# A change to a kernel

A Trainium2 kernel in raw Bass. Each change is traced through the code before it is run; then its result is given, and at the end why.

## The inputs

From the reference program:

~~~python
D_MODEL = 1024
BATCH = 1
SEQ = 256
DEPTH = 4
N_MIXERS = 3
EPS = 1e-6
N_GLA = (DEPTH + 2) // 3
N_SGU = (DEPTH + 1) // 3
N_FOX = DEPTH // 3
GLA_HEADS = 4
GLA_DK = D_MODEL // (2 * GLA_HEADS)
GLA_DV = D_MODEL // GLA_HEADS
GLA_KD = GLA_HEADS * GLA_DK
GLA_VD = GLA_HEADS * GLA_DV
GLA_RANK = 16
GLA_NORMALIZER = 16.0
GLA_CHUNK = 64
GLA_IN = 2 * GLA_KD + 2 * GLA_VD + GLA_RANK
SGU_WIDTH = D_MODEL
SGU_GROUPS = 4
SGU_GDIM = SGU_WIDTH // SGU_GROUPS
SGU_CHUNK = 128
SGU_IN = 3 * SGU_WIDTH
FOX_HEADS = 16
FOX_DH = 64
FOX_AD = FOX_HEADS * FOX_DH
FOX_BLOCK = 128
FOX_IN = 4 * FOX_AD + FOX_HEADS
FORGET_BIAS_INIT = 2.0
DEPTH_2 = 1
D_CONV = D_MODEL
CONV_WIDTH = 3
HEAD_DIM = 64
HEADS_PER_GROUP = 8
DILATED_GROUPS = ((128, 1), (512, 4), (2048, 16))
N_ATTN_HEADS = HEADS_PER_GROUP * len(DILATED_GROUPS)
D_ATTN = N_ATTN_HEADS * HEAD_DIM
D_ATTN_OUT = HEADS_PER_GROUP * HEAD_DIM
BLOCK = 128
ROT_DIM = HEAD_DIM // 4
ROPE_THETA = 500000.0
PEER_HEADS = 8
def setup_inputs(seed=0):
    out = dict(first_inputs(seed))
    for name, value in second_inputs(seed + 1).items():
        if name != "x":
            out[name + "_2"] = value
    return out
def setup_inputs(seed=0):
    import zlib
    import numpy as np
    out = dict(_drawn_inputs(seed))
    spreads = {}
    factors = {'fox_b_f': 2.865,
     'norm_mix_2': 15.166,
     'gate_bias_2': 33.517,
     'norm_ffn_2': 112.72,
     'final_norm_2': 185.467,
     'peer_w_query_2': 2.916,
     'peer_sub_keys_2': 2.883,
     'peer_down_2': 3.521,
     'peer_up_2': 2.864,
     'w_attn_out_2': 4.625}
    for name, (base, spread) in spreads.items():
        noise = np.random.default_rng([zlib.crc32(name.encode()), seed]).standard_normal(out[name].shape)
        drawn = base * np.exp(spread * noise) if base else spread * noise
        out[name] = __import__('jax').numpy.asarray(drawn.astype(out[name].dtype))
    for name, factor in factors.items():
        out[name] = (out[name] * factor).astype(out[name].dtype)
    return out
~~~

## The kernel

This version passes the check below. Parts that the changes do not touch are left out, as marked.

~~~python
from contextlib import ExitStack
import numpy as np
import concourse.bass as bass
from concourse import mybir
F32 = mybir.dt.float32
I32 = mybir.dt.int32
U32 = mybir.dt.uint32
ALU = mybir.AluOpType
ACT = mybir.ActivationFunctionType
X = mybir.AxisListType.X
ds = bass.ds
P = 128
T = 2
D = 1024
KC = D // P
N = 512
EPS = 1e-6
DEPTH = 4
GH, DK, DV = 4, 128, 256
RANK = 16
LEVELS = 7
SG = 4
AH, DH = 16, 64
NG, GHD = 3, 8
ROT = 8
PH, TOPK, NK = 8, 16, 128
SLOTS = 8
MAGIC = 1.5 * 2.0 ** 23
TWO_PI = (6.28125, 1.9340515136718750e-3, 1.2556659146e-6)
PI_SAFE = 3.1415925
BLOCKS = {}
# ... lines 32 to 35 left out
    BLOCKS[_name] = _at
    _at += _n
CONV_COLS = [D, 2 * D, D + N, 2 * D + N, 0, N]
GATE_COLS = [3 * D + 4608 + i * N for i in range(4)]
# ... lines 40 to 42 left out
    ident = np.eye(P, dtype=np.float32)
# ... lines 44 to 62 left out
def build(nc, A, out, stop=99):
    with ExitStack() as ctx:
        def sb(name, shape, dt=F32):
            return ctx.enter_context(nc.sbuf_tensor(name, shape, dt))
        sems = {}
        def S(name):
            if name not in sems:
                sems[name] = ctx.enter_context(nc.semaphore(name))
            return sems[name]
        ring = sb("ring", [P, 2, KC * N])
        mring = sb("mring", [P, 4, D])
        acc = sb("acc", [P, 3 * D])
        x = sb("x", [P, T, D])
        hT = sb("hT", [P, KC, T * P])
        gateb = sb("gateb", [P, 2, D])
# ... lines 78 to 84 left out
        ident = sb("ident", [P, P])
# ... lines 86 to 120 left out
        ppos = sb("ppos", [P, TOPK], U32)
        pab = sb("pab", [P, 2, TOPK], U32)
        pabf = sb("pabf", [P, 2, TOPK])
        psel = sb("psel", [P, 2, TOPK])
        pidf = sb("pidf", [P, TOPK])
        idx = sb("idx", [P, 2, TOPK], U32)
        pex = gpost[:, 0:32].rearrange("p (a b) -> p a b", a=2)
        pa = gpost[:, 32:64].rearrange("p (a b) -> p a b", a=2)
        pcoef = gpost[:, 64:96].rearrange("p (a b) -> p a b", a=2)
        psm = gpost[:, 96:98].rearrange("p (a b) -> p a b", a=2)
        sqf = gpost[:, 100:100 + 2 * T]
        bank = [ctx.enter_context(nc.psum_tensor(f"bank{i}", [P, N], F32)) for i in range(8)]
        def at(off, *shape):
            size = int(np.prod(shape))
            v = big[:, off:off + size]
            if len(shape) == 2:
                return v.rearrange("p (a b) -> p a b", b=shape[1])
            if len(shape) == 3:
                return v.rearrange("p (a b c) -> p a b c", b=shape[1], c=shape[2])
            if len(shape) == 4:
                return v.rearrange("p (a b c d) -> p a b c d", b=shape[1], c=shape[2], d=shape[3])
            return v
# ... lines 143 to 149 left out
        Q = [at(W0 + 3 * D + i * D, GH * T * P) for i in (0, 1)]
        K = [at(W0 + 5 * D + i * D, GH * T * P) for i in (0, 1)]
        Dd = [at(W0 + 7 * D + i * D, GH * T * P) for i in (0, 1)]
        AT = at(W0 + 9 * D, T, GH * P)
        AX = at(W0 + 10 * D, GH, P)
# ... lines 155 to 159 left out
        WF = 8 * D + 2 * T * AH * (DH + 2)
# ... lines 161 to 164 left out
        QO, KO, VO, GC, GA = 0, 1536, 3072, 4608, 5632
# ... lines 166 to 175 left out
        def bufs(n):
            return fox_bufs if n < 4 else hyb_bufs
        pk = at(2 * D, 2 * P)
        pk2 = at(2 * D + 256, 2 * P)
        cand = at(2 * D + 512, TOPK, TOPK)
        cand2 = at(2 * D + 768, TOPK * TOPK)
        hot = at(3 * D, 2, TOPK, TOPK)
        diag = ghead[:, 0:4 * P].rearrange("p (s n) -> p s n", n=P)
        zero = ghead[:, 4 * P:5 * P]
        qq = at(0, T, 2 * D)
        u = at(4 * D, T, D)
        pqT = at(6 * D, 2 * PH, T * P)
        skT = at(10 * D, 2 * PH, P)
        skr = at(12 * D, 2 * PH, P)
        sc = at(14 * D, T, 2 * D)
        up = at(6 * D, SLOTS, D)
        dn = ring[:, :, :].rearrange("p a n -> p (a n)").rearrange("p (s d) -> p s d", d=D)
        block = ctx.enter_context(nc.Block())
        CONSTS = 10 + SG + T + 2
        LINKS, BEST = 20, 11
        ORDER = {}
        def orderer(eng, name):
            ORDER[name] = 0
            def link(ins, wait=True):
                ORDER[name] += 1
                ins.then_inc(S(name), 1)
                if wait:
                    eng.wait_ge(S(name), ORDER[name])
            return link
        NORMS = ["norm0", "head0", "post0", "norm1", "ln", "post1", "norm2", "qk", "post2", "norm3", "head3",
                 "post3", "mix", "ffn", "final"]
        def nth(tag):
            return NORMS.index(tag) + 1
        @block.sync
        def _(sp):
            def load(dst, src, sem):
                sp.dma_start(dst, src).then_inc(S(sem), 16)
# ... lines 213 to 218 left out
            def src_of(w, col):
                return w.rearrange("(k p) n -> p k n", p=P)[:, :, ds(col, N)]
            def put(slot, src):
                sp.dma_start(ring[:, slot, :].rearrange("p (k n) -> p k n", n=src.shape[2]), src) \
                    .then_inc(S(f"w_landed{slot}"), 16)
            def stream(name, n, w):
                b0 = BLOCKS[name]
                start = 1 if b0 == 0 else 0
                def pair(i):
                    for slot in range(2):
                        sp.wait_ge(S("proj_done1"), b0 + 2 * i + slot - 1)
                        put(slot, src_of(w, i * (2 * N) + slot * N))
                if n // 2 - start > 1:
                    with sp.Fori(start, n // 2) as i:
                        pair(i)
                elif n // 2 - start == 1:
                    pair(start)
            def one(b, src):
                sp.wait_ge(S("proj_done1"), b - 1)
                put(b % 2, src)
# ... lines 239 to 298 left out
            one(BLOCKS["conv"], src_of(A["w_conv_out_2"][0], 0))
            one(BLOCKS["conv"] + 1, src_of(A["w_conv_out_2"][0], N))
            one(BLOCKS["attn"], A["w_attn_out_2"][0].rearrange("(k p) n -> p k n", p=P))
            stream("hyb_out", 2, A["w_out_2"][0])
            if stop < 6:
                return
            stream("query", 4, A["peer_w_query_2"][0])
            sp.wait_ge(S("merged"), 1)
            load(skr, A["peer_sub_keys_2"][0].rearrange("h c k d -> k (h c) d"), "sk_in")
            if stop < 7:
                return
            for t in range(T):
                sp.wait_ge(S("out_ready"), t + 1)
                sp.dma_start(out[0, t * P:(t + 1) * P, :], at(t * D, D)).then_inc(S("out_stored"), 16)
            sp.wait_ge(S("out_stored"), 16 * T)
        @block.gpsimd
        def _(pool):
            link = orderer(pool, "pool_order")
            link(nc.gpsimd.memset(ones[:, :], 1.0), wait=False)
            nc.gpsimd.memset(alT[:, :], 1.0).then_inc(S("ones_set"), 1)
            def modulation(L):
                if L:
                    pool.wait_ge(S("mod_read"), L)
                link(nc.gpsimd.memset(acc[:, :], 0.0))
                pool.dma_start(acc[0:1, :], A["b_mod"][L:L + 1, :]).then_inc(S("acc_init"), 16)
                if L:
                    pool.wait_ge(S("mod_ready"), L)
                pool.dma_start(gpost[:, :], A["norm_post_g"][L:L + 1, :].to_broadcast([P, D])) \
                    .then_inc(S("gpost_in"), 16)
                w = A["w_mod"][L].rearrange("(p k) n -> p k n", k=KC)
                for third in range(3):
                    def four(i, first=False):
                        for q in range(4):
                            if not first:
                                pool.wait_ge(S("mod_sum"), (L * 3 + third) * KC + 4 * i + q - 3)
                            pool.dma_start(mring[:, q, :],
                                           w[:, ds(4 * i + q, 1), third * D:(third + 1) * D]
                                           .rearrange("p a n -> p (a n)")) \
                                .then_inc(S(f"mod_landed{q}"), 16)
                    for i in range(2):
                        four(i, first=(L == 0 and third == 0 and i == 0))
            modulation(0)
            if stop < 1:
                return
            for L in range(1, DEPTH):
                if stop < L:
                    return
                modulation(L)
            if stop < 7:
                return
            for t in range(T):
                def two_heads(i):
                    for half in range(2):
                        h = i * 2 + half + t * PH
                        pool.wait_ge(S("idx_ready"), h + 1)
                        for kind, buf, tab in (("dn", dn, "peer_down_2"), ("up", up, "peer_up_2")):
                            for e in range(TOPK):
                                s = e % SLOTS
                                use = h * 2 + e // SLOTS
                                pool.wait_ge(S(f"{kind}_used{s}"), use + 1)
                                pool.nop(nofuse=True)
                                pool.indirect_dma_start(
                                    out=buf[:, s, :], out_offset=None, in_=A[tab][0],
                                    in_offset=bass.IndirectOffsetOnAxis(ap=idx[:, half, e:e + 1], axis=0)
                                ).then_inc(S(f"{kind}_landed{s}"), 16)
                with pool.Fori(0, PH // 2) as i:
                    two_heads(i)
        @block.tensor
        def _(pe):
            mm, tr = nc.tensor.matmul, nc.tensor.transpose
            def transpose_in(src, tag, chunks=KC, banks=(2, 3, 4, 5)):
                for k in range(chunks):
                    for t in range(T):
                        last = tr(bank[banks[k // 2]][:, (k % 2) * 256 + t * P:(k % 2) * 256 + (t + 1) * P],
                                  src(t, k), ident[:, :])
                    if k % 2:
                        last.then_inc(S(tag), 1)
            def half_block(b, slot, t, rhs=None):
                if t == 0:
                    pe.wait_ge(S(f"w_landed{slot}"), (b - slot) * 8 + 16)
                pe.wait_ge(S(f"evac{t}"), b + 1)
                for k in range(KC):
                    last = mm(bank[t][:, :], hT[:, k, t * P:(t + 1) * P], ring[:, slot, k * N:(k + 1) * N],
                              start=(k == 0), stop=(k == KC - 1))
                last.then_inc(S(f"proj_done{t}"), 1)
            def block_products(b, slot):
                for t in range(T):
                    half_block(b, slot, t)
            def one_block(b):
                block_products(b, b % 2)
            def project(name, n):
                b0 = BLOCKS[name]
                def pair(i):
                    for slot in range(2):
                        block_products(b0 + 2 * i + slot, slot)
                if n > 2:
                    with pe.Fori(0, n // 2) as i:
                        pair(i)
                else:
                    pair(0)
            def low_columns(n, tag):
                pe.wait_ge(S("wlow_in"), 7 * 16)
                for t in range(T):
                    for k in range(KC):
                        last = mm(bank[6][:, t * RANK:(t + 1) * RANK], hT[:, k, t * P:(t + 1) * P],
                                  wlow[:, n, k, :], start=(k == 0), stop=(k == KC - 1))
                last.then_inc(S(tag), 1)
            def mod_reduce(L):
                pe.wait_ge(S("mod_sum"), L * 3 * KC + 2 * KC)
                for j in range(2 * KC):
                    last = mm(bank[2][:, j:j + 1], acc[:, j * P:(j + 1) * P], ones[:, 0:1], start=True, stop=True)
                last.then_inc(S("mod_cols"), 1)
            def gate_reduce(L):
                pe.wait_ge(S("mod_sum"), (L + 1) * 3 * KC)
                for i in range(2):
                    last = mm(bank[3 + i][:, :], ones[:, :], acc[:, 2 * D + i * N:2 * D + (i + 1) * N],
                              start=True, stop=True)
                last.then_inc(S("mod_read"), 1)
            def quads(first, count, q, k, v, kd, between):
                def transposed(n, src, bk):
                    for h in range(4):
                        for t in range(T):
                            last = tr(bank[bk + h // 2][0:kd, (h % 2) * 256 + t * P:(h % 2) * 256 + (t + 1) * P],
                                      src(n, h, t), ident[:, :])
                    last.then_inc(S("att_T"), 1)
# ... lines 424 to 543 left out
                def between(n):
                    if n < 3:
                        one_block(b0 + 5 + n)
# ... lines 547 to 549 left out
            pe.wait_ge(S("rows_in"), 4 * 16)
            tr(bank[7][:, 0:64], rows[:, :], ident[0:64, 0:64]).then_inc(S("colsT"), 1)
            pe.wait_ge(S("ones_set"), 1)
            pe.wait_ge(S("pool_order"), 1)
# ... lines 554 to 592 left out
            def head(c0):
                return lambda n, h, t: hb[:, t, c0 + (4 * n + h) * DH:c0 + (4 * n + h + 1) * DH]
# ... lines 595 to 612 left out
            for half in (1, 0):
                for t in range(T):
                    if half == 0:
                        pe.wait_ge(S(f"evac{t}"), b + 1)
                    for k in range(4):
                        last = mm(bank[t + 6 * half][:, :], hT[:, k, t * P:(t + 1) * P],
                                  wv[:, k, half * N:(half + 1) * N], start=(k == 0), stop=(k == 3))
                    last.then_inc(S("attn_half") if half else S(f"proj_done{t}"), 1)
            pe.wait_ge(S("merged"), 1)
            transpose_in(lambda t, k: ha[:, t, k * P:(k + 1) * P], "mT")
            pe.wait_ge(S("mT_sb"), 1)
            project("hyb_out", 2)
            if stop < 6:
                return
            pe.wait_ge(S("u_ready"), 1)
            transpose_in(lambda t, k: u[:, t, k * P:(k + 1) * P], "uT")
            pe.wait_ge(S("uT_sb"), 1)
            project("query", 4)
            pe.wait_ge(S("sk_in"), 16)
            for g in range(4):
                for i in range(4):
                    last = tr(bank[2 + g][:, i * P:(i + 1) * P], skr[:, 4 * g + i, :], ident[:, :])
                last.then_inc(S("skT"), 1)
            for t in range(T):
                pe.wait_ge(S(f"evac{t}"), BLOCKS["query"] + 5)
            for r in range(2):
                pe.wait_ge(S("pq_sb"), r + 1)
                transpose_in(lambda t, k: qq[:, t, r * D + k * P:r * D + (k + 1) * P], "pqT")
            pe.wait_ge(S("pq_sb"), 3)
            for t in range(T):
                if t:
                    pe.wait_ge(S("sc_sb"), 1)
                for g in range(4):
                    for i in range(4):
                        hc = 4 * g + i
                        last = mm(bank[2 + g][:, i * P:(i + 1) * P], pqT[:, hc, t * P:(t + 1) * P],
                                  skT[:, hc, :], start=True, stop=True)
                    last.then_inc(S("sc_mm"), 1)
            if stop < 7:
                return
            for t in range(T):
                for i in range(2):
                    mm(bank[2 * t + i][:, :], ident[:, :], x[:, t, i * N:(i + 1) * N], start=True, stop=False,
                       skip_group_check=True)
                def two_heads(i):
                    for half in range(2):
                        h = i * 2 + half + t * PH
                        for e in range(TOPK):
                            s = e % SLOTS
                            pe.wait_ge(S("diag"), h * TOPK + e + 1)
                            pe.wait_ge(S(f"up_landed{s}"), (h * 2 + e // SLOTS + 1) * 16)
                            for c in range(2):
                                last = mm(bank[2 * t + c][:, :], diag[:, e % 4, :], up[:, s, c * N:(c + 1) * N],
                                          start=False, stop=False, skip_group_check=True)
                            last.then_inc(S(f"up_used{s}"), 1)
                with pe.Fori(0, PH // 2) as i:
                    two_heads(i)
# ... lines 670 to 674 left out
        def _(act):
            link = orderer(act, "act_order")
            af = nc.scalar.activation
            def half(b, t, dst):
                act.wait_ge(S(f"proj_done{t}"), b + 1)
                af(dst, bank[t][:, :], ACT.Copy).then_inc(S(f"evac{t}"), 1)
            def evac(b, slot, dst):
                for t in range(T):
                    half(b, t, dst(t))
            def one_block(b, buf, col):
                evac(b, b % 2, lambda t: buf[:, t, col:col + N])
            def project(name, n, dst):
                b0 = BLOCKS[name]
                def pair(i):
                    for slot in range(2):
                        evac(b0 + 2 * i + slot, slot, lambda t: dst[:, t, ds(i * (2 * N) + slot * N, N)])
                if n > 2:
                    with act.Fori(0, n // 2) as i:
                        pair(i)
                else:
                    pair(0)
            def evac_done(b):
                for t in range(T):
                    act.wait_ge(S(f"evac{t}"), b + 1)
            def root(tag, n, width):
                act.wait_ge(S("ssq"), nth(tag))
                link(af(rstd[:, 0:n], ssq[:, 0:n], ACT.Ln, scale=1.0 / width, bias=EPS))
                af(rstd[:, 0:n], rstd[:, 0:n], ACT.Exp, scale=-0.5).then_inc(S("root"), 1)
            def squares(src, tag, wait=True):
                for t in range(T):
                    last = af(xn[:, t, :], src[:, t, :], ACT.Square, accum_out=ssq[:, t:t + 1])
                last.then_inc(S("ssq"), 1)
                root(tag, T, D)
            def quads(first, count, kd, between):
                aqT, akT, aS, aPT = bufs(first)
                def q_in(n):
                    act.wait_ge(S("att_T"), 2 * n + 1)
                    for i in range(2):
                        last = af(aqT[0:kd, 2 * i:2 * i + 2, :].rearrange("p h n -> p (h n)"),
                                  bank[6 + i][0:kd, :], ACT.Copy)
                    last.then_inc(S("att_qT"), 1)
# ... lines 716 to 736 left out
            for L in range(DEPTH):
# ... lines 738 to 777 left out
                elif L == 1:
                    evac_done(b0 + 6)
                    for t in range(T):
                        link(af(g_in[:, t, D:2 * D], g_in[:, t, D:2 * D], ACT.Gelu_apprx_tanh,
                                accum_out=small[:, t:t + 1]), wait=(t == T - 1))
                    act.wait_ge(S("act_order"), ORDER["act_order"])
                    link(af(small[:, 2:4], small[:, 0:2], ACT.Copy, scale=-1.0 / D))
# ... lines 785 to 834 left out
            evac(b, b % 2, lambda t: ha[:, t, D:D + N])
            project("hyb_out", 2, ha[:, :, 2 * D:3 * D])
            if stop < 6:
                return
            act.wait_ge(S("x_ready"), 5)
            squares(x, "ffn")
            project("query", 4, qq)
            for t in range(T):
                for g in range(4):
                    act.wait_ge(S("sc_mm"), 4 * t + g + 1)
                    last = af(sc[:, t, g * N:(g + 1) * N], bank[2 + g][:, :], ACT.Copy)
                last.then_inc(S("sc_sb"), 1)
            if stop < 7:
                return
            for t in range(T):
                def two_heads(i):
                    for half in range(2):
                        h = i * 2 + half + t * PH
                        act.wait_ge(S("choice"), h * LINKS + BEST)
                        af(pex[:, half, :], pbest[:, half, :], ACT.Exp, bias=pneg[:, half, :],
                           accum_out=psm[:, half, :]).then_inc(S("pexp"), 1)
                        act.wait_ge(S(f"dn_used{SLOTS - 1}"), h * 2 + 3)
                        af(pa[:, half, :], pa[:, half, :], ACT.Gelu).then_inc(S("gelu"), 1)
                        act.wait_ge(S("coef"), h + 1)
                        for e in range(TOPK):
                            act.wait_ge(S(f"up_used{(e - 4) % SLOTS}"),
                                        h * 2 + (e - 4) // SLOTS + 2)
                            af(diag[:, e % 4, :], ident[:, :], ACT.Copy, scale=pcoef[:, half, e:e + 1]) \
                                .then_inc(S("diag"), 1)
# ... lines 864 to 873 left out
        def _(dve):
            v = nc.vector
            link = orderer(dve, "dve_order")
            def copy_banks(dst, tag, done, n=4, base=0):
                for i in range(n):
                    dve.wait_ge(S(tag), base + i + 1)
                    last = v.tensor_copy(dst[:, 2 * i:2 * i + 2, :].rearrange("p k n -> p (k n)"), bank[2 + i][:, :])
                last.then_inc(S(done), 1)
# ... lines 882 to 894 left out
            def mod_columns(L):
                dve.wait_ge(S("mod_cols"), L + 1)
                v.tensor_copy(modc[:, L % 2, 0, :], bank[2][:, 0:KC])
                v.scalar_tensor_tensor(out=modc[:, L % 2, 1, :], in0=bank[2][:, KC:2 * KC], scalar=1.0,
                                       in1=cols[:, L * KC:(L + 1) * KC], op0=ALU.add, op1=ALU.mult) \
                    .then_inc(S("mod_cols_sb"), 1)
            def mod_gate(L):
                dve.wait_ge(S("mod_read"), L + 1)
                dve.wait_ge(S("gpost_in"), 16 * (L + 1))
                for i in range(2):
                    last = v.tensor_tensor(gateb[:, L % 2, i * N:(i + 1) * N], bank[3 + i][:, :],
                                           gpost[:, i * N:(i + 1) * N], ALU.mult)
                last.then_inc(S("mod_ready"), 1)
            def root(tag, n, width, scale=None):
                dve.wait_ge(S("ssq"), nth(tag))
                var, y, w = ssq[:, 0:n], rstd[:, 0:n], newton[:, 0:n]
                dve.wait_ge(S("root"), nth(tag))
                v.tensor_scalar(var, var, 1.0 / width, EPS, ALU.mult, ALU.add)
                link(v.tensor_tensor(w, y, y, ALU.mult))
                link(v.tensor_tensor(w, w, var, ALU.mult))
                link(v.tensor_scalar(w, w, -0.5, 1.5, ALU.mult, ALU.add))
                link(v.tensor_tensor(y, y, w, ALU.mult))
                if scale is not None:
                    link(v.tensor_scalar(rstd[:, 0:scale[0]], rstd[:, 0:scale[0]], scale[1], None, ALU.mult))
            def normalize(tag, done):
                root(tag, T, D)
                for t in range(T):
                    last = v.tensor_scalar(xn[:, t, :], x[:, t, :], rstd[:, t:t + 1], None, ALU.mult)
                last.then_inc(S(done), 1)
            def quads(first, count, mask, out_of):
                aqT, akT, aS, aPT = bufs(first)
                kd = DH + 2 if first < 4 else DH
                def k_in(n):
                    dve.wait_ge(S("att_T"), 2 * n + 2)
                    for i in range(2):
                        last = v.tensor_copy(akT[0:kd, 2 * i:2 * i + 2, :].rearrange("p h n -> p (h n)"),
                                             bank[3 + i][0:kd, :])
                    last.then_inc(S("att_kT"), 1)
                k_in(first)
                for i in range(count):
# ... lines 935 to 945 left out
                    link(v.tensor_reduce(nm[:, :, 1:2], aS[:, :, P:3 * P], X, ALU.max))
                    v.tensor_scalar(anm[:, n, :], anm[:, n, :], -1.0, None, ALU.mult).then_inc(S("att_m"), 1)
                    dve.wait_ge(S("att_pt"), 3 * n + 2)
                    v.tensor_copy(aPT[:, 1, :, :].rearrange("p h n -> p (h n)"), bank[3][:, :]).then_inc(S("att_ptv"), 1)
# ... lines 950 to 984 left out
                def halves(a, lv):
                    return a.rearrange("p (n two l) -> p n two l", two=2, l=1 << (lv - 1))
                def exponents(lv):
                    if lv >= 3:
                        dve.wait_ge(S("lvl_qk"), L // 3 * (LEVELS + 1) + lv - 2)
                    size = 1 << (lv - 1)
                    n = GH * T * P // (2 * size)
                    bv, dv = halves(bfl, lv), halves(Dd[lv % 2], lv)
                    ref = bv[:, :, 0, size - 1:size].to_broadcast([P, n, size])
                    v.tensor_tensor(dv[:, :, 1, :], bv[:, :, 1, :], ref, ALU.subtract)
                    v.tensor_tensor(dv[:, :, 0, :], ref, bv[:, :, 0, :], ALU.subtract).then_inc(S("lvl_d"), 1)
                def decayed(lv):
                    dve.wait_ge(S("lvl_e"), L // 3 * (LEVELS + 1) + lv)
                    if lv >= 2:
                        dve.wait_ge(S("lvl"), L // 3 * (LEVELS + 2) + lv - 1)
                    e = halves(Dd[lv % 2], lv)
                    v.tensor_tensor(halves(Q[lv % 2], lv)[:, :, 1, :],
                                    halves(qT.rearrange("p h n -> p (h n)"), lv)[:, :, 1, :], e[:, :, 1, :], ALU.mult)
                    v.tensor_tensor(halves(K[lv % 2], lv)[:, :, 0, :],
                                    halves(kT.rearrange("p h n -> p (h n)"), lv)[:, :, 0, :], e[:, :, 0, :], ALU.mult) \
                        .then_inc(S("lvl_qk"), 1)
# ... lines 1006 to 1065 left out
            def fox():
# ... lines 1067 to 1080 left out
                F = bank[7][:, 0:T * AH].rearrange("p (t h) -> p t h", t=T).unsqueeze(3)
# ... lines 1082 to 1137 left out
            for i, (turn, shift) in enumerate(((0.25, np.pi / 2), (0.0, 0.0))):
# ... lines 1139 to 1145 left out
                link(v.tensor_scalar(r, r, float(shift), None, ALU.add))
                link(v.tensor_scalar(r, r, PI_SAFE, -PI_SAFE, ALU.min, ALU.max), wait=False)
            dve.wait_ge(S("dve_order"), ORDER["dve_order"])
            v.memset(acc[:, 64:65], 0.0).then_inc(S("angles"), 1)
            normalize("mix", "xn")
            for k in range(KC):
# ... lines 1152 to 1155 left out
            for t in range(T):
                dve.wait_ge(S(f"evac{t}"), BLOCKS["qkv"] + 7)
            dve.wait_ge(S("trig"), 1)
            HB = 2 * NG * GHD
# ... lines 1160 to 1170 left out
            link(last)
            v.tensor_scalar(hb[:, :, 0:1536], hb[:, :, 0:1536], DH ** -0.5, None, ALU.mult).then_inc(S("rotated"), 1)
            quads(4, 6, lambda i: 1 + i // 2, lambda i: od[:, :, i // 2, (i % 2) * 256:(i % 2 + 1) * 256])
            for t in range(T):
                dve.wait_ge(S(f"evac{t}"), BLOCKS["gates"] + 1)
            v.tensor_tensor(ha[:, :, D:2 * D], ha[:, :, D:2 * D], ha[:, :, 2 * D:3 * D], ALU.mult) \
                .then_inc(S("z_conv"), 1)
# ... lines 1178 to 1215 left out
            for t in range(T):
                dve.wait_ge(S(f"evac{t}"), BLOCKS["gates"] + 5)
            for t in range(T):
                last = v.tensor_tensor(hb[:, t, GC:GC + 2 * D], hb[:, t, GC:GC + 2 * D],
# ... lines 1220 to 1227 left out
            for t in range(T):
                dve.wait_ge(S(f"evac{t}"), BLOCKS["attn"] + 2)
            dve.wait_ge(S("gates"), 1)
            v.tensor_tensor(ha[:, :, 0:D], ha[:, :, 0:D], hb[:, :, GC:GC + D], ALU.mult)
# ... lines 1232 to 1234 left out
            for t in range(T):
                dve.wait_ge(S(f"evac{t}"), BLOCKS["hyb_out"] + 3)
            v.tensor_tensor(x[:, :, :], x[:, :, :], ha[:, :, 2 * D:3 * D], ALU.add).then_inc(S("x_ready"), 1)
            if stop < 6:
                return
            root("ffn", T, D)
            dve.wait_ge(S("last_rows_in"), 32)
            for t in range(T):
                last = v.scalar_tensor_tensor(out=u[:, t, :], in0=x[:, t, :], scalar=rstd[:, t:t + 1], in1=nffn[:, :],
                                              op0=ALU.mult, op1=ALU.mult)
            last.then_inc(S("u_ready"), 1)
            copy_banks(hT, "uT", "uT_sb")
            for g in range(4):
                dve.wait_ge(S("skT"), g + 1)
                last = v.tensor_copy(skT[:, 4 * g:4 * g + 4, :].rearrange("p i n -> p (i n)"), bank[2 + g][:, :])
            last.then_inc(S("pq_sb"), 1)
            for r in range(2):
                for i in range(4):
                    dve.wait_ge(S("pqT"), 4 * r + i + 1)
                    last = v.tensor_copy(pqT[:, 8 * r + 2 * i:8 * r + 2 * i + 2, :].rearrange("p i n -> p (i n)"),
                                         bank[2 + i][:, :])
                last.then_inc(S("pq_sb"), 1)
            if stop < 7:
                return
            link(v.memset(zero, 0.0), wait=False)
            def best16(vals, pos, src, src2, put):
                dve.nop(nofuse=True)
                for w in range(len(src)):
# ... lines 1263 to 1276 left out
                put(last)
            def choose(h, par):
                n = [0]
                def put(ins):
                    n[0] += 1
                    ins.then_inc(S("choice"), 1)
                    dve.wait_ge(S("choice"), h * LINKS + n[0])
                put(v.tensor_copy(pk, sc.rearrange("p t n -> p (t n)")[:, ds(h * 256, 256)]))
                best16([pv[:, c, :] for c in range(2)], [pix[:, c, :] for c in range(2)],
                       [pk[:, c * P:(c + 1) * P] for c in range(2)], [pk2[:, c * P:(c + 1) * P] for c in range(2)], put)
                v.tensor_copy(pixf[:, :, :], pix[:, :, :])
                put(v.tensor_tensor(cand, pv[:, 0, :].unsqueeze(2).to_broadcast([P, TOPK, TOPK]),
                                    pv[:, 1, :].unsqueeze(1).to_broadcast([P, TOPK, TOPK]), ALU.add))
                best16([pbest[:, par, :]], [ppos[:, :]], [cand.rearrange("p a b -> p (a b)")], [cand2], put)
                put(v.tensor_scalar(pneg[:, par, :], pbest[:, par, 0:1], -1.0, None, ALU.mult))
                assert n[0] == BEST
                v.tensor_single_scalar(pab[:, 0, :], ppos[:, :], 4, ALU.logical_shift_right)
                put(v.tensor_single_scalar(pab[:, 1, :], ppos[:, :], 15, ALU.bitwise_and))
                put(v.tensor_copy(pabf[:, :, :], pab[:, :, :]))
                for c in range(2):
                    put(v.tensor_tensor(hot[:, c, :, :], iota[:, :].unsqueeze(1).to_broadcast([P, TOPK, TOPK]),
                                        pabf[:, c, :].unsqueeze(2).to_broadcast([P, TOPK, TOPK]), ALU.is_equal))
                for c in range(2):
                    put(v.tensor_tensor(hot[:, c, :, :], hot[:, c, :, :],
                                        pixf[:, c, :].unsqueeze(1).to_broadcast([P, TOPK, TOPK]), ALU.mult))
                for c in range(2):
                    put(v.tensor_reduce(psel[:, c, :], hot[:, c, :, :], X, ALU.add))
                put(v.scalar_tensor_tensor(out=pidf[:, :], in0=psel[:, 0, :], scalar=float(NK), in1=psel[:, 1, :],
                                           op0=ALU.mult, op1=ALU.add))
                assert n[0] == LINKS, n[0]
            def publish(h, par):
                v.tensor_copy(idx[:, par, :], pidf[:, :]).then_inc(S("idx_ready"), 1)
            dve.wait_ge(S("sc_sb"), 2)
            for s in range(SLOTS):
                v.memset(dn[:, s, 0:1], 0.0).then_inc(S(f"dn_used{s}"), 1)
                v.memset(up[:, s, 0:1], 0.0).then_inc(S(f"up_used{s}"), 1)
            choose(0, 0)
            publish(0, 0)
            for t in range(T):
                def two_heads(i, final=False):
                    for half in range(2):
                        h = i * 2 + half + t * PH
                        nxt = not (final and half)
                        if nxt:
                            choose(h + 1, 1 - half)
                        for e in range(TOPK):
                            s = e % SLOTS
                            dve.wait_ge(S(f"dn_landed{s}"), (h * 2 + e // SLOTS + 1) * 16)
                            v.tensor_tensor_reduce(out=dn[:, s, :], in0=dn[:, s, :], in1=u[:, t, :], scale=1.0, scalar=0.0,
                                                   op0=ALU.mult, op1=ALU.add, accum_out=pa[:, half, e:e + 1]) \
                                .then_inc(S(f"dn_used{s}"), 1)
                        if nxt:
                            dve.wait_ge(S(f"up_used{SLOTS - 1}"), h * 2 + 1)
                            publish(h + 1, 1 - half)
                        dve.wait_ge(S("pexp"), h + 1)
                        v.reciprocal(psm[:, half, :], psm[:, half, :]).then_inc(S("coef_step"), 1)
                        dve.wait_ge(S("gelu"), h + 1)
                        dve.wait_ge(S("coef_step"), h + 1)
                        v.scalar_tensor_tensor(out=pcoef[:, half, :], in0=pa[:, half, :], scalar=psm[:, half, :],
                                               in1=pex[:, half, :], op0=ALU.mult, op1=ALU.mult).then_inc(S("coef"), 1)
                rounds = PH // 2 - (t == T - 1)
                with dve.Fori(0, rounds) as i:
                    two_heads(i)
                if t == T - 1:
                    two_heads(rounds, final=True)
            for t in range(T):
                dve.wait_ge(S("sq_final"), t + 1)
                last = v.tensor_tensor(ssq[:, t:t + 1], sqf[:, 2 * t:2 * t + 1], sqf[:, 2 * t + 1:2 * t + 2], ALU.add)
            last.then_inc(S("ssq"), 1)
            root("final", T, D)
            for t in range(T):
# ... lines 1348 to 1352 left out
_INS = ["x", "c", "norm_pre_g", "norm_post_g", "w_mod", "b_mod", "gla_w_in", "gla_w_a2", "gla_b_a",
# ... lines 1354 to 1357 left out
def kernel(**inputs):
# ... lines 1359 to 1364 left out
    for name, a in data.items():
        arrays[f"in_{name}"] = a
        views[name] = nc.dram_tensor(f"in_{name}", a.shape, mybir.dt.from_np(a.dtype), kind="ExternalInput").ap()
    out = nc.dram_tensor("out_0", (1, T * P, D), F32, kind="ExternalOutput").ap()
# ... lines 1369 to 1372 left out
~~~

## The check

Each version is built for the chip and then run in the instruction-level simulator with its race detector on. The run must end, and the outputs must be finite and agree with the reference within bounds. A version can fail by a data race, a semaphore race, a deadlock, NaN or inf, wrong values, a read of memory that it has not written, or a refusal by the build. The simulator fills memory that was never written with NaN and refuses most reads of bytes that still belong to an earlier tile. The race detector takes semaphore waits and drains, with what follows from them, as order. Queue order serves between TensorE's matmuls and transposes, except in the row-tile case below; on another engine it does not order a compute instruction's write after an earlier compute instruction's read, whatever the distance. It also counts as data races, when nothing orders them, two engines on one PSUM bank and 32-partition quadrant, reads included; two matmuls from different row tiles of one tiling mode into one bank and quadrant; and two Pool instructions in which different Q7 cores both read or both write the same 16 partitions, the cores being counted from each operand's start partition. A wait on an engine's compute instruction covers its earlier compute instructions. Most reads of SBUF or PSUM bytes last written under another tensor's name are refused, padding included.

## Change 1, to the kernel above

~~~diff
--- before.py
+++ after.py
@@ -124,6 +124,7 @@
         psel = sb("psel", [P, 2, TOPK])
         pidf = sb("pidf", [P, TOPK])
         idx = sb("idx", [P, 2, TOPK], U32)
+        idxu = sb("idxu", [P, 2, TOPK], U32)
         pex = gpost[:, 0:32].rearrange("p (a b) -> p a b", a=2)
         pa = gpost[:, 32:64].rearrange("p (a b) -> p a b", a=2)
         pcoef = gpost[:, 64:96].rearrange("p (a b) -> p a b", a=2)
@@ -182,14 +183,14 @@
         hot = at(3 * D, 2, TOPK, TOPK)
         diag = ghead[:, 0:4 * P].rearrange("p (s n) -> p s n", n=P)
         zero = ghead[:, 4 * P:5 * P]
-        qq = at(0, T, 2 * D)
         u = at(4 * D, T, D)
-        pqT = at(6 * D, 2 * PH, T * P)
+        up = at(6 * D, SLOTS, D)
+        qq = at(6 * D, 2, T, N)
+        pqT = at(8 * D, 2, 4, T * P)
         skT = at(10 * D, 2 * PH, P)
         skr = at(12 * D, 2 * PH, P)
         sc = at(14 * D, T, 2 * D)
-        up = at(6 * D, SLOTS, D)
-        dn = ring[:, :, :].rearrange("p a n -> p (a n)").rearrange("p (s d) -> p s d", d=D)
+        dn = [mring[:, i, :] for i in range(4)] + [acc[:, i * D:(i + 1) * D] for i in range(3)] + [gateb[:, 0, :]]
         block = ctx.enter_context(nc.Block())
         CONSTS = 10 + SG + T + 2
         LINKS, BEST = 20, 11
@@ -346,23 +347,26 @@
                 modulation(L)
             if stop < 7:
                 return
-            for t in range(T):
-                def two_heads(i):
-                    for half in range(2):
-                        h = i * 2 + half + t * PH
-                        pool.wait_ge(S("idx_ready"), h + 1)
-                        for kind, buf, tab in (("dn", dn, "peer_down_2"), ("up", up, "peer_up_2")):
-                            for e in range(TOPK):
-                                s = e % SLOTS
-                                use = h * 2 + e // SLOTS
-                                pool.wait_ge(S(f"{kind}_used{s}"), use + 1)
-                                pool.nop(nofuse=True)
-                                pool.indirect_dma_start(
-                                    out=buf[:, s, :], out_offset=None, in_=A[tab][0],
-                                    in_offset=bass.IndirectOffsetOnAxis(ap=idx[:, half, e:e + 1], axis=0)
-                                ).then_inc(S(f"{kind}_landed{s}"), 16)
-                with pool.Fori(0, PH // 2) as i:
-                    two_heads(i)
+            def gather(h, par, kind, tab, index):
+                pool.wait_ge(S(f"{kind}_picks"), h + 1)
+                for e in range(TOPK):
+                    s = e % SLOTS
+                    pool.wait_ge(S(f"{kind}_used{s}"), h * 2 + e // SLOTS + 1)
+                    pool.nop(nofuse=True)
+                    pool.indirect_dma_start(
+                        out=dn[s] if kind == "dn" else up[:, s, :], out_offset=None, in_=A[tab][0],
+                        in_offset=bass.IndirectOffsetOnAxis(ap=index[:, par, e:e + 1], axis=0)
+                    ).then_inc(S(f"{kind}_landed{s}"), 16)
+            def two_heads(h, final=False):
+                for half in range(2):
+                    if not (final and half):
+                        gather(h + half + 1, 1 - half, "dn", "peer_down_2", idx)
+                    gather(h + half, half, "up", "peer_up_2", idxu)
+            gather(0, 0, "dn", "peer_down_2", idx)
+            pool.wait_ge(S("sc_sb"), 4)
+            with pool.Fori(0, PH - 1) as i:
+                two_heads(i * 2)
+            two_heads(2 * PH - 2, final=True)
         @block.tensor
         def _(pe):
             mm, tr = nc.tensor.matmul, nc.tensor.transpose
@@ -627,27 +631,29 @@
             pe.wait_ge(S("u_ready"), 1)
             transpose_in(lambda t, k: u[:, t, k * P:(k + 1) * P], "uT")
             pe.wait_ge(S("uT_sb"), 1)
-            project("query", 4)
             pe.wait_ge(S("sk_in"), 16)
             for g in range(4):
                 for i in range(4):
                     last = tr(bank[2 + g][:, i * P:(i + 1) * P], skr[:, 4 * g + i, :], ident[:, :])
                 last.then_inc(S("skT"), 1)
-            for t in range(T):
-                pe.wait_ge(S(f"evac{t}"), BLOCKS["query"] + 5)
-            for r in range(2):
-                pe.wait_ge(S("pq_sb"), r + 1)
-                transpose_in(lambda t, k: qq[:, t, r * D + k * P:r * D + (k + 1) * P], "pqT")
-            pe.wait_ge(S("pq_sb"), 3)
-            for t in range(T):
-                if t:
-                    pe.wait_ge(S("sc_sb"), 1)
-                for g in range(4):
+            for b in range(4):
+                one_block(BLOCKS["query"] + b)
+                for t in range(T):
+                    pe.wait_ge(S(f"evac{t}"), BLOCKS["query"] + b + 2)
+                pe.wait_ge(S("pq_sb"), b + 1)
+                for i in range(4):
+                    for t in range(T):
+                        last = tr(bank[6 + i // 2][:, (i % 2) * 256 + t * P:(i % 2) * 256 + (t + 1) * P],
+                                  qq[:, b % 2, t, i * P:(i + 1) * P], ident[:, :])
+                last.then_inc(S("pqT"), 1)
+                pe.wait_ge(S("pq_sb"), b + 2)
+                if b:
+                    pe.wait_ge(S("sc_sb"), b)
+                for t in range(T):
                     for i in range(4):
-                        hc = 4 * g + i
-                        last = mm(bank[2 + g][:, i * P:(i + 1) * P], pqT[:, hc, t * P:(t + 1) * P],
-                                  skT[:, hc, :], start=True, stop=True)
-                    last.then_inc(S("sc_mm"), 1)
+                        last = mm(bank[4 + t][:, i * P:(i + 1) * P], pqT[:, b % 2, i, t * P:(t + 1) * P],
+                                  skT[:, 4 * b + i, :], start=True, stop=True)
+                last.then_inc(S("sc_mm"), 1)
             if stop < 7:
                 return
             for t in range(T):
@@ -838,11 +844,20 @@
                 return
             act.wait_ge(S("x_ready"), 5)
             squares(x, "ffn")
-            project("query", 4, qq)
-            for t in range(T):
-                for g in range(4):
-                    act.wait_ge(S("sc_mm"), 4 * t + g + 1)
-                    last = af(sc[:, t, g * N:(g + 1) * N], bank[2 + g][:, :], ACT.Copy)
+            for g in range(4):
+                act.wait_ge(S("skT"), g + 1)
+                last = af(skT[:, 4 * g:4 * g + 4, :].rearrange("p i n -> p (i n)"), bank[2 + g][:, :], ACT.Copy)
+            last.then_inc(S("pq_sb"), 1)
+            for b in range(4):
+                evac(BLOCKS["query"] + b, b % 2, lambda t: qq[:, b % 2, t, :])
+                act.wait_ge(S("pqT"), b + 1)
+                for i in range(2):
+                    last = af(pqT[:, b % 2, 2 * i:2 * i + 2, :].rearrange("p i n -> p (i n)"), bank[6 + i][:, :],
+                              ACT.Copy)
+                last.then_inc(S("pq_sb"), 1)
+                act.wait_ge(S("sc_mm"), b + 1)
+                for t in range(T):
+                    last = af(sc[:, t, b * N:(b + 1) * N], bank[4 + t][:, :], ACT.Copy)
                 last.then_inc(S("sc_sb"), 1)
             if stop < 7:
                 return
@@ -1244,16 +1259,6 @@
                                               op0=ALU.mult, op1=ALU.mult)
             last.then_inc(S("u_ready"), 1)
             copy_banks(hT, "uT", "uT_sb")
-            for g in range(4):
-                dve.wait_ge(S("skT"), g + 1)
-                last = v.tensor_copy(skT[:, 4 * g:4 * g + 4, :].rearrange("p i n -> p (i n)"), bank[2 + g][:, :])
-            last.then_inc(S("pq_sb"), 1)
-            for r in range(2):
-                for i in range(4):
-                    dve.wait_ge(S("pqT"), 4 * r + i + 1)
-                    last = v.tensor_copy(pqT[:, 8 * r + 2 * i:8 * r + 2 * i + 2, :].rearrange("p i n -> p (i n)"),
-                                         bank[2 + i][:, :])
-                last.then_inc(S("pq_sb"), 1)
             if stop < 7:
                 return
             link(v.memset(zero, 0.0), wait=False)
@@ -1304,41 +1309,52 @@
                 put(v.scalar_tensor_tensor(out=pidf[:, :], in0=psel[:, 0, :], scalar=float(NK), in1=psel[:, 1, :],
                                            op0=ALU.mult, op1=ALU.add))
                 assert n[0] == LINKS, n[0]
-            def publish(h, par):
-                v.tensor_copy(idx[:, par, :], pidf[:, :]).then_inc(S("idx_ready"), 1)
-            dve.wait_ge(S("sc_sb"), 2)
+            def dots(h, par, t):
+                for e in range(TOPK):
+                    s = e % SLOTS
+                    dve.wait_ge(S(f"dn_landed{s}"), (h * 2 + e // SLOTS + 1) * 16)
+                    v.tensor_tensor_reduce(out=dn[s], in0=dn[s], in1=u[:, t, :], scale=1.0, scalar=0.0,
+                                           op0=ALU.mult, op1=ALU.add, accum_out=pa[:, par, e:e + 1]) \
+                        .then_inc(S(f"dn_used{s}"), 1)
+            def weights(h, par):
+                dve.wait_ge(S("pexp"), h + 1)
+                v.reciprocal(psm[:, par, :], psm[:, par, :]).then_inc(S("coef_step"), 1)
+                dve.wait_ge(S("gelu"), h + 1)
+                dve.wait_ge(S("coef_step"), h + 1)
+                v.scalar_tensor_tensor(out=pcoef[:, par, :], in0=pa[:, par, :], scalar=psm[:, par, :],
+                                       in1=pex[:, par, :], op0=ALU.mult, op1=ALU.mult).then_inc(S("coef"), 1)
+            def pick_dn(par):
+                v.tensor_copy(idx[:, par, :], pidf[:, :]).then_inc(S("dn_picks"), 1)
+            def pick_up(h, par):
+                dve.wait_ge(S("dn_picks"), h + 1)
+                v.tensor_copy(idxu[:, par, :], idx[:, par, :]).then_inc(S("up_picks"), 1)
             for s in range(SLOTS):
-                v.memset(dn[:, s, 0:1], 0.0).then_inc(S(f"dn_used{s}"), 1)
+                v.memset(dn[s][:, 0:1], 0.0).then_inc(S(f"dn_used{s}"), 1)
+            dve.wait_ge(S("sc_sb"), 1)
+            for h in range(2):
+                choose(h, h)
+                pick_dn(h)
+            pick_up(0, 0)
+            dots(0, 0, 0)
+            dve.wait_ge(S("sc_sb"), 4)
+            for s in range(SLOTS):
                 v.memset(up[:, s, 0:1], 0.0).then_inc(S(f"up_used{s}"), 1)
-            choose(0, 0)
-            publish(0, 0)
-            for t in range(T):
-                def two_heads(i, final=False):
+            for t in range(T):
+                def two_heads(h, cross=False):
+                    final = cross and t == T - 1
                     for half in range(2):
-                        h = i * 2 + half + t * PH
-                        nxt = not (final and half)
-                        if nxt:
-                            choose(h + 1, 1 - half)
-                        for e in range(TOPK):
-                            s = e % SLOTS
-                            dve.wait_ge(S(f"dn_landed{s}"), (h * 2 + e // SLOTS + 1) * 16)
-                            v.tensor_tensor_reduce(out=dn[:, s, :], in0=dn[:, s, :], in1=u[:, t, :], scale=1.0, scalar=0.0,
-                                                   op0=ALU.mult, op1=ALU.add, accum_out=pa[:, half, e:e + 1]) \
-                                .then_inc(S(f"dn_used{s}"), 1)
-                        if nxt:
-                            dve.wait_ge(S(f"up_used{SLOTS - 1}"), h * 2 + 1)
-                            publish(h + 1, 1 - half)
-                        dve.wait_ge(S("pexp"), h + 1)
-                        v.reciprocal(psm[:, half, :], psm[:, half, :]).then_inc(S("coef_step"), 1)
-                        dve.wait_ge(S("gelu"), h + 1)
-                        dve.wait_ge(S("coef_step"), h + 1)
-                        v.scalar_tensor_tensor(out=pcoef[:, half, :], in0=pa[:, half, :], scalar=psm[:, half, :],
-                                               in1=pex[:, half, :], op0=ALU.mult, op1=ALU.mult).then_inc(S("coef"), 1)
-                rounds = PH // 2 - (t == T - 1)
-                with dve.Fori(0, rounds) as i:
-                    two_heads(i)
-                if t == T - 1:
-                    two_heads(rounds, final=True)
+                        if not (final and half):
+                            dots(h + half + 1, 1 - half, t + (cross and half))
+                        weights(h + half, half)
+                        if not final:
+                            choose(h + half + 2, half)
+                            pick_dn(half)
+                        if not (final and half):
+                            dve.wait_ge(S(f"up_used{SLOTS - 1}"), (h + half) * 2 + 1)
+                            pick_up(h + half + 1, 1 - half)
+                with dve.Fori(0, PH // 2 - 1) as i:
+                    two_heads(i * 2 + t * PH)
+                two_heads((t + 1) * PH - 2, cross=True)
             for t in range(T):
                 dve.wait_ge(S("sq_final"), t + 1)
                 last = v.tensor_tensor(ssq[:, t:t + 1], sqf[:, 2 * t:2 * t + 1], sqf[:, 2 * t + 1:2 * t + 2], ALU.add)
~~~

### Trace

1. Hunks in order.
- New tensor `idxu`, 128 bytes per partition.
- `qq` moves to 6D..8D as `[2, T, N]`, `pqT` to 8D..10D as `[2, 4, 256]`. `up` stays at 6D..14D. `dn` becomes eight `[P, D]` views of `mring`, `acc` and `gateb[:, 0]`.
- Pool: `gather` with `dn_picks`/`up_picks`; order dn 0, then dn h+1, up h.
- PE: skT transposes first, then per query block: projection (banks 0, 1), transposes (6, 7), scores (4, 5).
- ACT: evacuates skT, qq, pqT and sc; counts `pq_sb` and `sc_sb` per block.
- DVE: loses the skT and pqT copies; `dots`, `weights`, `pick_dn` and `pick_up` are reordered.

2. Shapes. qq holds 2·2·512 = 2048 = 2D elements, pqT 2·4·256 = 2D, skT 10D..12D, skr 12D..14D, sc 14D..18D. None of them overlaps another. Of the buffers in this hunk, only `up` overlaps the first four. `cand2` ends at 3D and `hot` at 3D+512, below `u` at 4D, so `choose` can run beside the query projection.

3. Banks at the start of the query part. PE waits `uT_sb` before writing skT into banks 2..5. ACT waits `skT` g+1 per bank, copies, and raises `pq_sb` to 1. Block 0 scores go to banks 4 and 5 after `pq_sb` 2, which covers ACT's earlier reads there.

4. Query block b=0. `half_block` raises `proj_done`; ACT writes `qq[:, 0, t]`; PE waits `evac` ≥ base+2, the value after this block (a block waits base+b+1 before it starts). Transposes fill banks 6, 6, 7, 7; `pqT` becomes 1; ACT copies both; `pq_sb` 2; scores; `sc_mm` 1; ACT copies banks 4 and 5; `sc_sb` 1.
Middle b=2: qq slot 0 is rewritten by ACT after its own wait for `pqT` 1 (block 0's transposes). pqT slot 0 is rewritten after `sc_mm` 1. Banks 6, 7: PE waits `pq_sb` 3, which is after block 1's copy. Banks 4, 5: PE waits `sc_sb` 2.
Last b=3: `pq_sb` 5, `sc_sb` 4. One `sc_mm` per block comes on the t=1 matmul; the skill's tensor-engine page says matmuls complete in program order, so it covers t=0.

5. Are features paired correctly? `qq` columns i·P of block b are hc = 4b+i, multiplied by `skT[:, 4*b+i]` and stored at `b*N + i*P`. That is the former layout. Block b holds heads 2b and 2b+1 of each t. `sc_sb` 1 therefore suffices for `choose(0)` and `choose(1)`, and `sc_sb` 4 precedes `choose(2)`.

6. Ring slots. The sync stream still fills by `slot`, while PE now uses `b % 2` of the global block number. The former `project` needed `(b - slot) * 8 + 16` to be a multiple of 16, so the query base is even and both agree.

7. May `up` be overwritten? DVE's memsets and Pool's first up gather both follow `sc_sb` 4. That comes after PE's last read of qq, pqT, skT and skr. PE's x matmuls take banks 0, 1 (evac waited) and 2, 3 (read only before `pq_sb` 1).

8. The dn views. DVE memsets column 0, Pool waits `dn_used{s}` ≥ 1, and a full row lands before `dots` reads it. `mring`'s modulation loads were summed long before, and `acc` was read by PE before `mod_ready`. `gateb[:, 0]` belongs to L = 0 and 2. Whether `nffn` or the final norm row aliases one of these is in left-out lines. No printed line shows a later read of them, so no fault can be drawn from this.

9. DVE heads. Start: picks 0 and 1, `pick_up(0)`, `dots(0)`. In t=0, h=0, half=0: `dots(1,1,0)`, `weights(0,0)`, `choose(2,0)`, `pick_dn(0)`, wait `up_used7` ≥ 1, `pick_up(1,1)`. The loop gives h = 0, 2, 4. Cross h=6: `dots(7,1,0)`, `choose(8)`, `dots(8,0,1)`, `choose(9)`. For t=1 the loop gives h = 8, 10, 12, the last choose being 15. Final h=14: `dots(15,1,1)`, `weights(14)`, `pick_up(15)`, `weights(15)`. All 16 heads appear once, with the right `u`.

10. Pool: dn 0, then seven trips h = 0..12 and a final 14. That gives dn 1..15 and up 0..15. Can it block? dn h+1 needs `dn_picks` h+2, made by iteration h−1, and `dn_used` 2h+3, met by `dots(h)`; its second eight need 2h+4 from the first half of `dots(h+1)`. Up h needs `up_picks` h+1, also from iteration h−1. Its second eight need PE, hence `weights(h)`, which needs `dots(h+1)`, whose gathers were queued before up h, and ACT's `pexp` and `gelu`. The chain advances.

11. ACT side for head h: `choice` ≥ 20h+11, then `dn_used7` ≥ 2h+3 (1 from the memset plus 2(h+1)), then `coef`. Its first diag wait is `up_used4` ≥ 1, reached by the memset, which depends only on ACT's already issued sc copies. The chain is not circular.

12. Does lookahead overwrite anything live? `pbest`/`pneg` of parity half are rewritten by `choose(h+2)` after `weights(h)` waited `pexp` h+1. `pa[:, 1-half]` is rewritten by `dots(h+1)` after `gelu` h and `coef` of h−1; `choose(h+1)`'s waits cover the DVE read. `pex` and `psm` for h+2 wait on `choice`, whose link follows the coefficient op. `pcoef` for h+2 waits `gelu` h+3, later in ACT's queue than head h's diags.

13. Index buffers. `pick_dn` for h+2 rewrites `idx[:, half]` after `dots(h)` saw all sixteen rows land. The DVE read of it in `pick_up(h)` is covered by `choose(h+2)`'s waits. `pick_up` waits `dn_picks` h+1 before reading. `idxu[:, 1-half]` is rewritten after `up_used7` ≥ 2h+1, meaning PE finished head h−1. At h=1 that is 3: one memset plus two uses of head 0. These waits need the new second buffer, and `idxu` provides it.

14. Increments: `dn_picks` and `up_picks` come from DVE alone. `up_used` comes from DVE once, then PE, and PE's first needs `coef` 1, later on DVE than the memsets. Operands are legal: ACT reads PSUM and writes SBUF fp32, and Pool's gathers touch no PSUM.

15. Weighing: no printed line yields a fault. The riskiest new access is `pick_dn` overwriting `idx` while up gathers lag; it is closed by `index=idxu` for up and the `dn_landed` waits in `dots`. The remaining doubt is an unseen alias of `acc`, `mring` or `gateb[:, 0]`. The forecast is a pass.

Verdict before the run: it passes the check (chance of passing: 86 in 100).

### Result

The version deadlocked.

~~~text
DeadlockException: Deadlock detected!
simulate(): machine quiescent with 50 timeline(s) still parked — deadlock:
  core 0 I-3325: parked on SemWait { wait: SyncWait { sync_type: semaphore, id: 114, ant_name: Some("sk_in"), wait_mode: sem_ge_imm, wait_value: Some(16), wait_reg: None }, receive_overhead_ns: 29 }
  core 0 I-4639: parked on SemWait {
~~~

## Trying a fix

The message parks I-3325 on `sk_in` for 16; I-4639's wait is cut off. The only printed wait on `sk_in` is PE's. Change 1 removed `project("query", 4)` from in front of it, so PE now needs `skr` before any query projection. The sync queue still runs `stream("query", 4, ...)` before loading `skr`. With query base b0, its four puts wait for `proj_done1` of b0-1, b0, b0+1 and b0+2. PE has finished blocks through b0-1, so the count is b0: two puts pass and the third parks. It needs query block 0, which stands behind PE's wait for the load behind that put. The repair can issue the load before the query stream, retaining its `merged` wait. Moving PE's wait back behind the projections would undo the per-block scores.

~~~diff
--- before.py
+++ after.py
@@ -304,7 +304,7 @@
             if stop < 6:
                 return
-            stream("query", 4, A["peer_w_query_2"][0])
             sp.wait_ge(S("merged"), 1)
             load(skr, A["peer_sub_keys_2"][0].rearrange("h c k d -> k (h c) d"), "sk_in")
+            stream("query", 4, A["peer_w_query_2"][0])
             if stop < 7:
                 return
~~~

`merged` precedes the `hyb_out` projection, whose weights are already queued, so the sync queue passes it and issues the load without any query block. PE then reaches block 0 and the stream advances. The new risk is that `skr` is written earlier: the `proj_done1` waits no longer precede it, and only `merged` guards 12D..14D, whose former users are likely finished by then. Aliases of the new `dn` rows remain unseen. A pass is likelier than not. Chance of passing: 77 in 100.

The patched version passed the check.

The run confirms that the park on `sk_in` is gone and that no second fault lay behind it in the check; the patched version was not run on a chip. It is a cure, and the `merged` wait now in front of the query stream adds no order to it: the first query put already needs the first hyb_out block, which follows `merged`. The forecast's "the `proj_done1` waits no longer precede it" holds for the query stream alone; those of `stream("hyb_out", ...)` still precede the load. That 12D..14D was free rested on left-out lines.

## Why change 1 failed

The code decides the case: each queue stops at its own wait, so the load of `skr` is not issued until the query stream's waits in front of it are met, and the third of these needs a query block that stands behind PE's wait for that load. A chip would hang too (not run). The Trainium skill's page on debugging hangs names unsatisfiable semaphore waits as a cause, and its DMA page has the issuing sequencer wait before dispatch. Before the change, `project("query", 4)` stood before the wait for the keys, so the same sync order was harmless.

The trace in hindsight. The first error is an omission in step 3. It says "PE waits `uT_sb` before writing skT into banks 2..5" and skips the next wait, `pe.wait_ge(S("sk_in"), 16)`. Step 4 then begins block b=0 as if it were reachable.

Step 6 examined the sync stream's slot parity only, and did not run `sp.wait_ge(S("proj_done1"), b0 + 2 * i + slot - 1)` or ask what is queued after it. The diff leaves the sync block untouched, and no step checked its order against the moved TensorE wait.

The printed lines were enough, as the patched version shows by reordering them alone. Step 10's deadlock search covered the gather phase, step 11's the ACT side of a head, and step 15's "no printed line yields a fault" is false. Step 11 also says that the `up` memset "depends only on ACT's already issued sc copies"; on DVE it stands behind `dots(0, 0, 0)` as well, which needs Pool's first gathers. That closes no circle and did not decide the run.

To carry over. When a wait is moved ahead of work on one engine, find the increment on its issuing queue and run every wait in front of it by hand. If one of them needs the work that now stands behind the moved wait, the queues deadlock, even when the issuing queue is not in the diff.
